# A change to a kernel

A Trainium2 kernel in raw Bass. Each change is traced through the code before it is run; then its result is given, and at the end why.

## The inputs

From the reference program:

~~~python
D_MODEL = 1024
BATCH = 1
SEQ = 1024
DEPTH = 1
DEC_BATCH = 1
DEC_SEQ = 64
PAST_LEN = 512
CHUNK = 64
CONV_W = 4
D_RNN = 1024
RG_BLOCKS = 8
RG_BW = D_RNN // RG_BLOCKS
RG_C = 8.0
D_ML = 2 * D_MODEL
H_ML = 8
DH_IN = D_ML // H_ML
DK = 128
DV = 256
D_FF = 4 * D_MODEL
EPS = 1e-6
IN_SIZES = (D_RNN, D_RNN, D_ML, D_ML, H_ML, H_ML, D_MODEL, D_MODEL)
D_IN_TOTAL = 2 * D_RNN + 2 * D_ML + 2 * H_ML + 2 * D_MODEL
kernel_name = 'hawk_mlstm_parallel_streaming_step'
~~~

The reference program's inputs, by name, type and shape:

~~~text
x_prompt: float32 [1, 1024, 1024]
x_sample: float32 [1, 64, 1024]
state_rglru_conv: float32 [1, 1, 3, 1024]
state_rglru_h: float32 [1, 1, 1024]
state_mlstm_conv: float32 [1, 1, 3, 2048]
state_mlstm_C: float32 [1, 1, 8, 256, 128]
state_mlstm_n: float32 [1, 1, 8, 128]
state_mlstm_m: float32 [1, 1, 8]
norm_mix: float32 [1, 1024]
w_in: float32 [1, 1024, 8208]
b_if: float32 [1, 16]
conv_rglru_w: float32 [1, 4, 1024]
conv_rglru_b: float32 [1, 1024]
rglru_wa: float32 [1, 8, 128, 128]
rglru_ba: float32 [1, 1024]
rglru_wx: float32 [1, 8, 128, 128]
rglru_bx: float32 [1, 1024]
rglru_lambda: float32 [1, 1024]
conv_mlstm_w: float32 [1, 4, 2048]
conv_mlstm_b: float32 [1, 2048]
mlstm_wq: float32 [1, 8, 256, 128]
mlstm_wk: float32 [1, 8, 256, 128]
mlstm_wv: float32 [1, 8, 256, 256]
w_branch_a: float32 [1, 1024, 1024]
w_branch_b: float32 [1, 2048, 1024]
w_out: float32 [1, 1024, 1024]
norm_mlp: float32 [1, 1024]
w_mlp_up: float32 [1, 1024, 4096]
w_mlp_down: float32 [1, 4096, 1024]
norm_final: float32 [1024]
~~~

## The kernel

This version passes the check below. Parts that the changes do not touch are left out, as marked.

~~~python
from contextlib import ExitStack
import numpy as np
import concourse.bass as bass
from concourse import mybir
F32 = mybir.dt.float32
F32R = mybir.dt.float32r
ACT = mybir.ActivationFunctionType
ALU = mybir.AluOpType
P = 128
D_MODEL = 1024
SEQ = 1024
DEC_SEQ = 64
# ... lines 13 to 22 left out
KB = D_MODEL // P
# ... lines 24 to 27 left out
TILES = 3
TW = COLS // TILES
BANK = 512
# ... lines 31 to 50 left out
GROUPS = D_FF // D_MODEL
# ... lines 52 to 71 left out
LAST_TILES = [(0, 512), (512, 904), (904, COLS)]
LAST_W = max(hi - lo for lo, hi in LAST_TILES)
POOL_BLOCKS = (4, 4, 2)
LAST_BANKS = 4
W_LAST = W_END - 2 * KB
HALF = (COLS + TAIL + 1) // 2
HT = HALF // 2
FIRST, SECOND = slice(0, HALF), slice(COLS - HALF, COLS)
NEW = slice(HALF, COLS)
DUP = 2 * HALF - COLS
FORMS = 7
B11, T1, T2, B21, T3, B22, T4 = range(FORMS)
P5, P6, P2, P7, P1, P3, P4 = range(1, FORMS + 1)
OPERAND = {P1: B11, P5: T1, P6: T2, P2: B21, P7: T3, P3: B22, P4: T4}
UP_GROUPS = GROUPS
DOWN_GROUPS = GROUPS - 1
# ... lines 88 to 94 stand in the diff
    def put(v, f, j):
        nonlocal count
        count += 1
        at[v, f, j] = count
    for n in range(KB):
        for f in first_blocks[n // 4]:
            put(0, f, n % 4)
    for f in (T3, B22, T4):
        for j in range(4):
            put(0, f, j)
    for v in range(1, DOWN_GROUPS + 1):
        for f in range(FORMS):
            for half in range(2):
                put(v, f, half)
    return at, count
HI_AT, HI_LAST = form_counts(((B11, T1), (B21, T2)))
LO_AT, LO_LAST = form_counts(((B11, T1), (T2, B21)))
STORED = {B11: 0, T3: 1, B21: 2, B22: 3, T1: 4, T2: 5, T4: 6}
WSLOTS = 4
STAGES = 3
# ... lines 115 to 123 left out
S_COLS = S_M0 + 1
XC, R, I, TH, G, SQ, H, GG = range(8)
# ... lines 126 to 134 left out
def build(nc, x_t, small_d, rowmask_d, w_d, c0_d, rows_d, mixa_d, y_d, conv_d, hlast_d, c_d, n_d, m_d):
    outer = ExitStack()
    sb_in = lambda st, name, shape, dt=F32: st.enter_context(nc.sbuf_tensor(name, shape, dt))
    sb = lambda name, shape, dt=F32: sb_in(outer, name, shape, dt)
    sem = lambda name: outer.enter_context(nc.semaphore(name))
    ps = outer.enter_context(nc.psum_tensor("ps", [P, 8, BANK], F32))
    slot_a, slot_b = ps[:, 0:3, 0:TW], ps[:, 3:6, 0:TW]
# ... lines 142 to 145 left out
    with ExitStack() as st:
        low = [[sb_in(st, f"form{f}_{part}", [P, 4, HALF], F32R) for part in ("hi", "lo")] for f in range(4)]
# ... lines 148 to 150 left out
    acc = sb("acc", [P, KB, COLS])
# ... lines 152 to 154 left out
    small = sb("small", [P, S_COLS])
# ... lines 156 to 198 left out
    with ExitStack() as st:
        act_hi = sb_in(st, "act_hi", [P, KB, COLS], F32R)
        act_lo = sb_in(st, "act_lo", [P, KB, COLS], F32R)
        tmp = sb_in(st, "tmp", [P, 4, COLS])
    with ExitStack() as st:
        high = [[sb_in(st, f"form{f}_{part}", [P, 4, HALF], F32R) for part in ("hi", "lo")] for f in range(4, FORMS)]
        stage = sb_in(st, "stage", [P, STAGES, 2 * HALF])
        hi3 = sb_in(st, "hi3", [P, CHUNK], F32R)
        lo3 = sb_in(st, "lo3", [P, CHUNK], F32R)
        sb_in(st, "gap0", [P, 2 * KB * COLS - 3 * 8 * HALF - STAGES * 2 * HALF - 2 * CHUNK])
# ... lines 209 to 212 left out
        snap1 = sb_in(st, "snap1", [P, HALF])
        sb_in(st, "gap2", [P, COLS - CHUNK - HALF])
        snap2 = sb_in(st, "snap2", [P, HALF])
# ... lines 216 to 226 left out
    sq = tmp[:, 0, 0:2 * LAST_W].rearrange("p (a c) -> p a c", a=2)
    acc_flat = acc[:].rearrange("p a c -> p (a c)")
    def quarters(t, first, n):
        return t[:, first * HALF:(first + n) * HALF].rearrange("p (f c) -> p f c", f=n)
    hid_q = [quarters(stage[:].rearrange("p a c -> p (a c)"), 0, 4), quarters(acc_flat, 3, 4)]
    hid_t = [quarters(acc_flat, 0, 3), quarters(acc_flat, 7, 3)]
    raw11, raw12, raw21 = w_raw[:, 0, :], w_raw[:, 1, :], rstd[:, 0:CHUNK]
    raw22s = [rstd[:, CHUNK:2 * CHUNK], raw22[:]]
    w_his = [w_hi[:, 0, :], w_hi[:, 1, :], hi2[:], hi3[:]]
    w_los = [w_lo[:, 0, :], w_lo[:, 1, :], lo2[:], lo3[:]]
    pairs = [ps[:, 2 * j:2 * j + 2, 0:HT] for j in range(4)]
    snap4 = small[:, 0:HALF]
    def as2(ap):
        return ap.rearrange("p (a b) -> p a b", a=2)
    kz = bc[:, 2, :]
    vt3 = vt[:].rearrange("p (c v) -> p c v", v=VW)
    conv1, conv2 = vt[:, 0:COLS], vt[:, COLS:2 * COLS]
    s_small, s_rowmask, s_raw0, s_raw1 = sem("small_in"), sem("rowmask_in"), sem("raw0_in"), sem("raw1_in")
    s_raw = [s_raw0, s_raw1]
    s_x = [sem(f"x_in{j}") for j in range(KB)]
    s_whi, s_wlo = sem("chunk_hi"), sem("chunk_split")
    s_chunk = sem("chunk_multiplied")
    s_drA, s_drB = sem("slot_a_drained"), sem("slot_b_drained")
# ... lines 250 to 254 left out
    s_sq, s_ssum, s_norm, s_std, s_rstd, s_nhi, s_nlo = [sem(n) for n in (
# ... lines 256 to 282 left out
    g_in = [sem(f"row_in{j}") for j in range(2)]
    g_gb, g_u = [sem(f"early_gb_in{j}") for j in range(2)], sem("early_gb_scaled")
    s_fill = [sem(f"early_gb_stored{j}") for j in range(2)]
    o_e, o_t, o_st = sem("res_scaled_half"), sem("res_combined"), sem("res_stored")
# ... lines 287 to 289 left out
    w_add, v_hi, v_lo = sem("weights_combined"), sem("weight_form_hi"), sem("weight_form_split")
    s_mm, s_snap, s_q = sem("product_done"), sem("partial_copied"), sem("quarter_out")
    h_step, h_add = sem("hid_step"), sem("mixer_step")
    h_st = [sem(f"hid_stored{j}") for j in range(2)]
    h_in = [sem(f"hid_in{j}") for j in range(STAGES)]
    f_mm, f_prod, f_acc, f_gain = [sem("final_" + n) for n in ("mm", "product", "added", "gain")]
    f_yv, f_yp = sem("final_y_dve"), sem("final_y_pool")
    gb_d = nc.dram_tensor("early_gb", (2, P, COLS), F32, kind="Internal").ap()
    x2_d = nc.dram_tensor("residual", (KB, P, COLS), F32, kind="Internal").ap()
    forms_d = nc.dram_tensor("hid_forms", (DOWN_GROUPS * FORMS, P, 4, HALF), F32, kind="Internal").ap()
    hid_d = nc.dram_tensor("hid", (KB, P, COLS), F32, kind="Internal").ap()
    block = outer.enter_context(nc.Block())
    def as3(ap):
        return ap.rearrange("p (a b) -> p a b", a=TILES)
    def blk(t, n):
        if isinstance(n, int):
            return t[:, n, :]
        return t[:, bass.ds(n, 1), :].rearrange("p a c -> p (a c)")
    def gain(n):
        return small[:, S_GAIN + n:S_GAIN + n + 1]
    def gain3(n):
        if isinstance(n, int):
            return small[:, S_GAIN + 2 * KB + n:S_GAIN + 2 * KB + n + 1]
        return small[:, bass.ds(n + S_GAIN + 2 * KB, 1)]
    def gain2(n):
        if isinstance(n, int):
            return small[:, S_GAIN + KB + n:S_GAIN + KB + n + 1]
        return small[:, bass.ds(n + S_GAIN + KB, 1)]
    def weights_at(group, r):
        if isinstance(group, int) and group < UP_GROUPS:
            first, second = W_MLP + 32 * group + 2 * r, W_MLP + 32 * group + 2 * (r + 4)
        else:
            first = 32 * group + (W_MLP - 32 * UP_GROUPS + 16 + 4 * r)
            second = first + 2
        return first, second
    def index(group, r, product):
        q = FORMS * 4 * group + FORMS * r + product
        if isinstance(group, int) and 4 * group + r == UNITS - 1 and product in (P3, P4):
            q -= 1
        return q
    def slot_of(group, r, product):
        if isinstance(group, int):
            return index(group, r, product) % WSLOTS
        return (FORMS * r + product) % WSLOTS
    def bank(group, r, product):
        return pairs[slot_of(group, r, product)]
    def hid_out(group, r):
        rows = 4 + 2 * (r % 2)
        if isinstance(group, int) and group == UP_GROUPS - 1:
            return acc[:, rows, FIRST], acc[:, rows, SECOND], acc[:, rows + 1, FIRST], acc[:, rows + 1, SECOND]
        return [hid_q[r % 2][:, j, :] for j in range(4)]
    def hid_free(group, r):
        if isinstance(group, int) and group == UP_GROUPS - 1:
            return [(h_st[s], 32 * 6 + (16 if r >= 2 and s == r % 2 else 0)) for s in range(2)]
        if isinstance(group, int) and group == 0 and r < 2:
            return []
        return [(h_st[r % 2], 64 * group + 32 * (r // 2))]
    def following(group, r):
# ... lines 348 to 353 stand in the diff
    def rg_free(kind, i, half):
        done, count = rg_drained(kind, i, half)
        return done, count - 1
    def down_weights(c):
        if c < 2:
            return w_his[c], w_los[c]
        if c < 10:
# ... lines 361 to 364 left out
    def last_rstd(lo, hi, blocks):
        return rstd[:, lo:hi].rearrange("p (a c) -> p a c", a=1).broadcast_to([P, blocks, hi - lo])
# ... lines 367 to 370 left out
    def _(sp):
        sp.dma_start(small[:], small_d).then_inc(s_small, 16)
# ... lines 373 to 376 left out
        def fetch(j, c, at):
            src = w_d[at:at + 1] if isinstance(at, int) else w_d[bass.ds(sp.snap(at), 1)]
# ... lines 379 to 403 left out
        for first, end, at in ORDER:
            more(first, end, at)
        def raw(dst, n, inc):
            src = w_d[n:n + 1] if isinstance(n, int) else w_d[bass.ds(sp.snap(n), 1)]
            sp.dma_start(dst, src.rearrange("a p m -> p (a m)")).then_inc(inc, 16)
        def late22_11(group, r):
            u, start = 4 * group + r, isinstance(group, int) and group == 0
            first, second = weights_at(group, r)
            if start and r < 2:
                sp.wait_ge(*((s_ssum, 2 * KB - 1) if r else (s_nlo, 2 * KB)))
            else:
                sp.wait_ge(v_lo, FORMS * (u - 2) + P4 + 1)
# ... lines 416 to 421 left out
        def late21_12(group, r):
            u, start = 4 * group + r, isinstance(group, int) and group == 0
            first, second = weights_at(group, r)
            if not (start and r == 0):
                sp.wait_ge(v_lo, index(group, r, P7) - FORMS + 1)
# ... lines 427 to 436 left out
        def up_weights(group):
            for r in range(4):
                u = 4 * group + r
                first = 32 * group + (W_MLP + 2 * r)
                sp.wait_ge(v_lo, index(group, r, P4) - 2 * FORMS + 1)
# ... lines 442 to 444 left out
                sp.wait_ge(v_lo, index(group, r, P7) - FORMS + 1)
# ... lines 446 to 448 left out
        def stage_free(n):
            s = n % STAGES
            if n < STAGES:
                sp.wait_ge(h_st[0], 32 * 6)
            elif n - STAGES < 2 * FORMS * DOWN_GROUPS:
                v, f, half = (n - STAGES) // (2 * FORMS) + 1, (n - STAGES) % (2 * FORMS) // 2, (n - STAGES) % 2
                sp.wait_ge(s_nlo, LO_AT[v, f, half])
            else:
                sp.wait_ge(s_nlo, n - STAGES - 2 * FORMS * DOWN_GROUPS + (LO_LAST + 1))
            return stage[:, s, :], h_in[s]
        def pieces(v, first, end):
            for n in range(first, end):
                f, half = n // 2, n % 2
                dst, inc = stage_free(piece(v, f, half))
                src = forms_d[FORMS * (v - 1) + STORED[f], :, 2 * half:2 * half + 2, :]
                sp.dma_start(dst, src.rearrange("p j c -> p (j c)")).then_inc(inc, 16)
        def last_pieces(first, end):
# ... lines 466 to 474 stand in the diff
        sp.wait_ge(r_cs, 2 * KB)
        sp.wait_ge(m_cs2, 4 * HEADS)
        sp.dma_start(conv_d, cso[:]).then_inc(s_out, 16)
        sp.wait_ge(r_hs, 2 * KB)
        sp.dma_start(hlast_d, hso[:]).then_inc(s_out, 16)
        sp.wait_ge(m_no, 2 * HEADS)
        sp.dma_start(n_d, nso[:]).then_inc(s_out, 16)
        sp.wait_ge(w_dve, ROWS_DVE)
        sp.dma_start(m_d, mso[:]).then_inc(s_out, 16)
        for group in range(UP_GROUPS - 1, ALL_GROUPS):
# ... lines 485 to 494 stand in the diff
                    pieces(v - 1, 3, 5)
                elif r == 1 and v > 1:
                    pieces(v - 1, 13, 14)
# ... lines 498 to 507 stand in the diff
                sp.wait_ge(w_add, 4 * UNITS - 1 + c)
            else:
                sp.wait_ge(s_wlo, W_MLP + c - 1)
            raw(w_raw[:, c % 2, :], W_LAST + c, (r_raw11, r_raw12)[c % 2])
        for t, (lo, hi) in enumerate(LAST_TILES):
            for done, js in ((f_yv, slice(POOL_BLOCKS[t], KB)), (f_yp, slice(0, POOL_BLOCKS[t]))):
                sp.wait_ge(done, t + 1)
                sp.dma_start(y_d[js, :, lo:hi].rearrange("j p c -> p j c"), acc[:, js, lo:hi]).then_inc(s_out, 16)
        sp.wait_ge(s_out, 16 * (4 + 2 * TILES))
        sp.wait_ge(m_cout, 32 * HEADS + 16)
    @block.gpsimd
    def _(pool):
# ... lines 520 to 537 left out
        def lo(group, r, product, src):
            q, s = index(group, r, product), slot_of(group, r, product)
            pool.wait_ge(v_hi, q + 1)
            nc.gpsimd.tensor_tensor(w_los[s], src, w_his[s].bitcast(F32), ALU.subtract).then_inc(v_lo, 1)
        def combine(out, a, b, op):
            nc.gpsimd.tensor_tensor(out, a, b, op).then_inc(w_add, 1)
        def sum1(group, r):
# ... lines 545 to 547 left out
            combine(wsum[:], raw21, raw22s[r % 2], ALU.add)
# ... lines 549 to 552 left out
        def sum2(group, r):
            pool.wait_ge(v_lo, index(group, r, P5) + 1)
            combine(wsum[:], wsum[:], raw11, ALU.subtract)
        def sum4(group, r):
            pool.wait_ge(r_raw12, 16 * (4 * group + r) + 16)
            pool.wait_ge(v_lo, index(group, r, P6) + 1)
            combine(wsum[:], raw12, wsum[:], ALU.subtract)
        def unit(group, r, final=False):
            n = following(group, r)
            sum4(group, r)
            lo(group, r, P7, raw21)
            if not final:
                lo(group, r, P1, raw11)
            lo(group, r, P3, wsum[:])
            if not final:
                pool.wait_ge(v_lo, index(group, r, P3) + 1)
                sum1(*n)
            lo(group, r, P4, raw22s[r % 2])
            if not final:
# ... lines 572 to 575 left out
                lo(*n, P2, raw12)
        pool.wait_ge(v_hi, 1)
        nc.gpsimd.tensor_tensor(w_los[0], raw11, w_his[0].bitcast(F32), ALU.subtract).then_inc(v_lo, 1)
        pool.wait_ge(s_nlo, LO_AT[0, T2, 2])
# ... lines 580 to 584 left out
        pool.wait_ge(s_nlo, LO_AT[0, T2, 3])
        lo(0, 0, P6, wsum[:])
        lo(0, 0, P2, raw12)
# ... lines 588 to 593 left out
        for c in range(2 * KB):
            hi_c, lo_c = down_weights(c)
            if c == 0:
                pool.wait_ge(s_mm, index(ALL_GROUPS - 1, 3, P2) + 1)
            elif c == 1:
                pool.wait_ge(s_mm, index(ALL_GROUPS - 1, 3, P7) + 1)
            elif c == 6:
                pool.wait_ge(s_mm, index(ALL_GROUPS - 1, 3, P3) + 1)
            elif c == 10:
                pool.wait_ge(s_nlo, LO_LAST + KB)
            elif c == 13:
                pool.wait_ge(s_mm, PRODUCTS)
# ... lines 606 to 609 left out
        for t, (lo, hi) in enumerate(LAST_TILES):
# ... lines 611 to 613 left out
            nc.gpsimd.tensor_tensor(y, y, last_rstd(lo, hi, POOL_BLOCKS[t]), ALU.mult).then_inc(f_yp, 1)
    @block.tensor
    def _(pe):
        def product(slot, blocks, rhs_hi, rhs_lo, before=None, done=None):
            last_k = len(blocks) - 1
            for k, (chunk, ws, off, last) in enumerate(blocks):
# ... lines 620 to 623 left out
                hi, lo = w_hi[:, ws, off:off + P], w_lo[:, ws, off:off + P]
# ... lines 625 to 630 left out
                elif k == last_k and done is not None:
                    mm.then_inc(done, 1)
# ... lines 633 to 650 left out
        def rg(i, first=False):
            for half in range(2):
# ... lines 653 to 657 left out
                product(at[XR], pick(c), *U, before=(lambda k: pe.wait_ge(s_nlo, k + 1)) if start else None)
# ... lines 659 to 700 left out
        def head(h):
# ... lines 702 to 704 left out
            product(0, [(c0, 0, 0, False), (None, 0, P, False)], *C,
                    before=lambda k: pe.wait_ge(m_clo, 2 * h + k + 1), done=s_k_mm)
# ... lines 707 to 723 left out
            def scores(c):
# ... lines 725 to 730 left out
                nc.tensor.transpose(ps[:, 2 + 3 * (c % 2), 0:P], kz[:, k0:k0 + CH],
                                    small[:, S_ID:S_ID + P]).then_inc(m_s_mm, 1)
# ... lines 733 to 776 left out
            for m in range(KB):
# ... lines 778 to 780 left out
                product(m % 2, [(first, ws, off, False), (None, ws, off + P, m % 2 == 1)], *Y,
                        before=lambda k: pe.wait_ge(m_ylo, 2 * h + k + 1), done=s_bb)
# ... lines 783 to 789 left out
        def wo(i):
            for half in range(2):
                pe.wait_ge(s_dr[half], (A_WO, B_WO)[half] + i)
                product(half, full(W_OUT + 4 * i + 2 * half), *A, before=lambda k: pe.wait_ge(s_nlo, KB + k + 1))
        loop(pe, KB // 2, wo)
        def multiply(group, r, product, ready):
            s, f, out = slot_of(group, r, product), OPERAND[product], bank(group, r, product)
            pe.wait_ge(v_lo, index(group, r, product) + 1)
            for k in range(4):
                if ready is not None and ready(f, k) is not None:
                    pe.wait_ge(s_nlo, ready(f, k))
# ... lines 801 to 806 left out
        def mean_square(group, r):
            b = 2 * slot_of(group, r, P4)
            pe.wait_ge(s_ssum, 2 * KB - 1)
            if r == 1:
                nc.tensor.matmul(ps[:, b, :], ones[:], tmp[:, 3, 0:BANK], start=True, stop=True)
                nc.tensor.matmul(ps[:, b + 1, :], ones[:], tmp[:, 3, BANK:2 * BANK], start=True, stop=True)\
                    .then_inc(s_norm, 1)
            else:
                nc.tensor.matmul(ps[:, b, 0:COLS - 2 * BANK], ones[:], tmp[:, 3, 2 * BANK:COLS], start=True, stop=True)\
                    .then_inc(s_norm, 1)
        def unit(group, r, ready, ready_next, final=False):
            u = 4 * group + r
            start = isinstance(group, int) and group == 0
            if not (start and r == 0):
                pe.wait_ge(s_q, QUARTERS * u - 2)
# ... lines 822 to 824 left out
            if not (start and r == 0):
                pe.wait_ge(s_q, QUARTERS * u - 1)
            multiply(group, r, P2, ready)
            if not (start and r == 0):
                pe.wait_ge(s_q, QUARTERS * u)
            multiply(group, r, P7, ready)
            pe.wait_ge(s_q, QUARTERS * u + 2)
            if not final:
                multiply(group, r, P1, ready_next)
            if start and r in (1, 2):
                pe.wait_ge(s_q, QUARTERS * u + 3)
                mean_square(group, r)
            multiply(group, r, P3, ready)
            pe.wait_ge(s_q, QUARTERS * u + 3)
            if start and r in (1, 2):
                pe.wait_ge(n2_dr, r + 1)
            multiply(group, r, P4, ready)
# ... lines 842 to 845 left out
        def group_of(group, first, following_first=None, final=False):
# ... lines 847 to 850 left out
        pe.wait_ge(v_lo, 1)
        for k in range(4):
            pe.wait_ge(s_nlo, LO_AT[0, B11, k])
            w_h, w_l = (w[:, k * P:(k + 1) * P] for w in (w_his[0], w_los[0]))
            for n, (l, x) in enumerate(((w_h, form[B11][0]), (w_h, form[B11][1]), (w_l, form[B11][0]))):
# ... lines 856 to 861 left out
        with pe.Fori(1, UP_GROUPS - 1) as group:
            group_of(group, None)
        group_of(UP_GROUPS - 1, None, by_pair(1))
        for group in range(UP_GROUPS, ALL_GROUPS):
            v = group - UP_GROUPS + 1
            group_of(group, by_pair(v), by_pair(v + 1), final=group == ALL_GROUPS - 1)
        def norm_tile(t):
            lo, hi = LAST_TILES[t]
            pe.wait_ge(s_ssum, 2 * KB - 1 + KB * t + KB)
            if t >= 2:
                pe.wait_ge(s_std, 1 + t - 1)
            nc.tensor.matmul(ps[:, 6 + t % 2, 0:hi - lo], ones[:], tmp[:, 1, lo:hi], start=True, stop=True)\
                .then_inc(s_norm, 1)
        pe.wait_ge(s_q, QUARTERS * UNITS - 2)
        for t, (lo, hi) in enumerate(LAST_TILES):
            for n in range(KB):
# ... lines 878 to 884 stand in the diff
                        pe.wait_ge(s_wlo, W_MLP + c + 1)
                    if q == 0:
                        pe.wait_ge(s_nlo, LO_LAST + k + 1)
                    wk_hi, wk_lo = (x[:, (k % 4) * P:(k % 4 + 1) * P] for x in down_weights(c))
                    x_hi, x_lo = (last_x[:, k, part, lo:hi] for part in range(2))
                    for m, (l, x) in enumerate(((wk_hi, x_hi), (wk_hi, x_lo), (wk_lo, x_hi))):
                        mm = nc.tensor.matmul(out, l, x, start=(k == 0 and m == 0), stop=(k == KB - 1 and m == 2))
# ... lines 892 to 894 left out
        norm_tile(TILES - 1)
    @block.scalar
    def _(act):
        def a(out, in_, f, inc, **kw):
            nc.scalar.activation(out, in_, f, **kw).then_inc(inc, 1)
# ... lines 900 to 913 left out
        a(rcol[:], ps[:, 6, 0:NCH], ACT.Sqrt, s_std, scale=1.0 / D_MODEL, bias=eps_c[:, 0:1])
        for t in range(TILES):
            act.wait_ge(n_bc, t + 1)
            a(rstd[:, t * TW:(t + 1) * TW], ps[:, 6 + t % 2, 0:TW], ACT.Copy, n_out)
# ... lines 918 to 929 left out
        def ga_store(n, i, half):
            act.wait_ge(*rg_drained(GA, i, half))
            dst = mixa_d[n:n + 1] if isinstance(n, int) else mixa_d[bass.ds(n, 1)]
            act.dma_start(dst.rearrange("a p c -> p (a c)"), acc[:, H, :]).then_inc(ga_st, 16)
# ... lines 934 to 981 left out
        for half in range(2):
# ... lines 983 to 987 left out
        def ao(i, half, last=False):
# ... lines 989 to 991 left out
            dst = mixa_d[bass.ds(n, 1)].rearrange("a p c -> p (a c)")
            act.wait_ge(s_dr[half], (A_AO, B_AO)[half] + i + 1)
            act.dma_start(dst, ga[:, half, :]).then_inc(ao_st[half], 16)
# ... lines 995 to 1036 left out
        for half in range(2):
# ... lines 1038 to 1104 left out
        def load(dram, n, dst, inc):
            act.dma_start(dst, dram[bass.ds(n, 1)].rearrange("a p c -> p (a c)")).then_inc(inc, 16)
        for n in range(KB):
# ... lines 1108 to 1122 left out
            if n in (2, 3):
                act.wait_ge(s_nlo, KB + n + 1)
# ... lines 1125 to 1128 left out
        act.wait_ge(s_nlo, KB + KB)
        for half in range(2):
# ... lines 1131 to 1139 left out
        def combined_hi(n):
            half, scratch = n % 2, tmp[:, n % 2, 0:HALF]
            if n < 4:
                act.wait_ge(o_t, n + 1)
                half_hi(T1, n, scratch, n)
            else:
                act.wait_ge(o_t, 2 * (n - 4) + 6)
                a(form[T2][0][:, n - 4, :], scratch, ACT.Copy, s_nhi)
        def keep(n):
            act.dma_start(x2_d[n], acc[:, n, :]).then_inc(o_st, 16)
        def scaled_half(n):
            a(tmp[:, n % 2, 0:HALF], acc[:, n - 4, SECOND], ACT.Copy, o_e, scale=gain2(n - 4))
        def wo(n):
            half = n % 2
            act.wait_ge(s_dr[half], (A_WO, B_WO)[half] + n // 2 + 1)
            half_hi(B11 if n < 4 else B21, n % 4, acc[:, n, FIRST], n)
# ... lines 1156 to 1160 left out
            if n + 2 < KB:
                act.wait_ge(s_nlo, LO_AT[0, T1 if n < 4 else T2, n % 4])
                load(x_t, n + 2, tmp[:, half, :], g_in[half])
        for n in range(KB - 1):
            wo(n)
        def copy1(u, x):
            a(as2(snap1[:]), x, ACT.Copy, s_snap)
# ... lines 1168 to 1175 left out
        half_hi(B21, 3, acc[:, KB - 1, FIRST], KB - 1)
# ... lines 1177 to 1180 left out
        act.wait_ge(s_nlo, LO_AT[0, T2, 3])
# ... lines 1182 to 1185 left out
        for j in range(4):
            a(t4_f[:, j, :], acc[:, j, SECOND], ACT.Copy, o_e, scale=gain2(j))
        keep(KB - 1)
        def norm_out(r):
            b = 2 * slot_of(0, r, P4)
            act.wait_ge(s_norm, 1 + r)
            for src, lo, hi in (((ps[:, b, :], 0, BANK), (ps[:, b + 1, :], BANK, 2 * BANK)) if r == 1 else
                                ((ps[:, b, 0:COLS - 2 * BANK], 2 * BANK, COLS),)):
                a(tmp[:, 3, lo:hi], src, ACT.Identity, n2_dr, scale=1.0 / D_MODEL, bias=eps_c[:, 0:1])
        def t3_hi():
            for j in range(4):
                act.wait_ge(o_t, 12 + j + 1)
                a(form[T3][0][:, j, :], t4_f[:, j, :], ACT.Copy, s_nhi)
        def b22_hi():
            for j in range(4):
                half_hi(B22, j, acc[:, 4 + j, SECOND], 4 + j)
        def t4_hi():
            for j in range(4):
                act.wait_ge(o_t, 16 + 2 * j + 2)
                a(form[T4][0][:, j, :], t4_f[:, j, :], ACT.Copy, s_nhi)
        def store(group, r):
            act.wait_ge(h_step, 8 * (4 * group + r) + 8)
            for src, first, n in ((hid_q[r % 2], 0, 4), (hid_t[r % 2], 4, 3)):
                dst = forms_d[bass.ds(FORMS * group + first, n)][:, :, r, :]
                act.dma_start(dst.rearrange("f p c -> p f c"), src).then_inc(h_st[r % 2], 16)
        def store_last(r):
            act.wait_ge(h_step, 8 * 4 * (UP_GROUPS - 1) + 4 * r + 4)
            rows = slice(4 + 2 * (r % 2), 6 + 2 * (r % 2))
            act.dma_start(hid_d[r:KB:4].rearrange("b p c -> p b c"), acc[:, rows, :]).then_inc(h_st[r % 2], 16)
        def staged_hi(v, f):
            for half in range(2):
                n = piece(v, f, half)
                act.wait_ge(h_in[n % STAGES], 16 * (n // STAGES) + 16)
                a(form[f][0][:, 2 * half:2 * half + 2, :].rearrange("p j c -> p (j c)"), stage[:, n % STAGES, :],
                  ACT.Copy, s_nhi)
        def last_hi(first):
            for b in range(first, first + 2):
                n = piece(DOWN_GROUPS + 1, 0, 0) + b
                act.wait_ge(h_in[n % STAGES], 16 * (n // STAGES) + 16)
# ... lines 1225 to 1232 stand in the diff
            u, n = 4 * group + r, following(group, r)
            between = between if between is not None else (lambda step: None)
            act.wait_ge(w_add, 4 * u + 2)
            w_form(group, r, P7, raw21)
            between(0)
            if not final:
                act.wait_ge(r_raw11, 16 * u + 32)
                w_form(group, r, P1, raw11)
            between(1)
            act.wait_ge(w_add, 4 * u + 4)
            w_form(group, r, P3, wsum[:])
            between(2)
            act.wait_ge(r_raw22[r % 2], 32 * group + (16 * (r // 2) + 16))
            w_form(group, r, P4, raw22s[r % 2])
            between(3)
            if not final:
# ... lines 1249 to 1253 left out
                copy1(u + 1, bank(group, r, P1))
# ... lines 1255 to 1258 left out
                w_form(*n, P2, raw12)
                between(6)
        act.wait_ge(w_add, 2)
        w_form(0, 0, P7, raw21)
# ... lines 1263 to 1267 left out
        w_form(0, 0, P3, wsum[:])
        act.wait_ge(r_raw22[0], 16)
        w_form(0, 0, P4, raw22s[0])
# ... lines 1271 to 1275 left out
        copy1(1, bank(0, 0, P1))
# ... lines 1277 to 1279 left out
        w_form(0, 1, P2, raw12)
        def stored(group, r):
            def between(step):
                if step == 3:
                    store(group, r)
                if step == 5 and isinstance(group, int) and group == 0 and r < 2:
# ... lines 1286 to 1292 left out
        with act.Fori(1, UP_GROUPS - 1) as group:
            up_group(group)
        def late(group, r):
            v = group - UP_GROUPS + 1
            def between(step):
                if step == 3 and group == UP_GROUPS - 1:
# ... lines 1299 to 1302 left out
                if step == 3 and (group, r) == (UP_GROUPS, 0):
                    store_last(3)
                if r == 2 and step == 6:
                    if v + 1 <= DOWN_GROUPS:
                        staged_hi(v + 1, B11)
                    else:
                        last_hi(0)
                if r == 3:
                    f = {1: T1, 2: T2, 3: B21, 4: T3, 6: B22}.get(step)
                    if v + 1 <= DOWN_GROUPS:
                        if f is not None:
                            act.wait_ge(s_mm, index(group, r, {1: P5, 2: P6, 3: P2, 4: P7, 6: P3}[step]) + 1)
                            staged_hi(v + 1, f)
                    elif step in (1, 2, 3):
                        act.wait_ge(s_mm, index(group, r, {1: P5, 2: P6, 3: P2}[step]) + 1)
                        last_hi(2 * step)
                if r == 0 and step == 0 and v >= 1:
                    act.wait_ge(s_mm, index(group, r, P5))
                    staged_hi(v, T4)
            return between
        for group in range(UP_GROUPS - 1, ALL_GROUPS):
# ... lines 1324 to 1333 stand in the diff
            act.wait_ge(s_sq, 2 * KB + q + 1)
            a(acc[:, n, lo:hi], acc[:, n, lo:hi], ACT.Copy, f_gain, scale=gain3(n))
        def last_std(t):
            lo, hi = LAST_TILES[t]
            act.wait_ge(s_norm, 3 + t + 1)
            nc.scalar.activation(rstd[:, lo:hi], ps[:, 6 + t % 2, 0:hi - lo], ACT.Sqrt, scale=1.0 / D_MODEL,
                                 bias=eps_c[:, 0:1]).then_inc(s_std, 1)
        for t in range(TILES):
# ... lines 1342 to 1345 left out
        last_std(TILES - 1)
    @block.vector
    def _(dve):
        V = nc.vector
        def stt(out, in0, scalar, in1, op0, op1, inc):
            V.scalar_tensor_tensor(out, in0, scalar, in1, op0, op1).then_inc(inc, 1)
        def tt(out, in0, in1, op, inc):
            V.tensor_tensor(out, in0, in1, op).then_inc(inc, 1)
# ... lines 1354 to 1356 left out
        lam = small[:, S_RG + 7:S_RG + 13 * KB:13]
        c = [c8[:, j, :] for j in range(8)]
        steps = [
            lambda: V.scalar_tensor_tensor(c[1], lam, -1.0, lam, ALU.mult, ALU.max),
            lambda: V.tensor_scalar(c[3], c[2], 2.0, None, ALU.add),
# ... lines 1362 to 1365 left out
        ] + [
            (lambda k=k: V.scalar_tensor_tensor(c[7], c[7], 1.0 / k, c[6], ALU.add, ALU.mult))
            for k in (13, 11, 9, 7, 5, 3)
        ] + [
            lambda: V.scalar_tensor_tensor(c[3], c[7], 1.0, c[5], ALU.add, ALU.mult),
            lambda: V.tensor_tensor(c[4], c[1], lam, ALU.subtract),
            lambda: V.tensor_scalar(c[4], c[4], -RG_C / 2, None, ALU.mult),
            lambda: V.scalar_tensor_tensor(c[0], c[3], -2 * RG_C, c[4], ALU.mult, ALU.add),
        ]
        steps[0]().then_inc(s_spv, 1)
        def rest(slot, dst, inc):
            tt(as3(dst), slot, as3(rstd[:]), ALU.mult, inc)
        for j in range(KB):
            dve.wait_ge(s_nhi, j + 1)
            stt(u_lo[:, j, :], acc[:, j, :], gain(j), u_hi[:, j, :].bitcast(F32), ALU.mult, ALU.subtract, s_nlo)
            dve.wait_ge(s_sq, j + 1)
            if j:
                if j >= 2:
                    dve.wait_ge(s_ssum, j - 1)
                tt(p0[:, 2, :], p0[:, 2, :], p0[:, j % 2, :], ALU.add, s_ssum)
# ... lines 1386 to 1388 left out
        ident = small[:, S_ID:S_ID + P]
# ... lines 1390 to 1396 left out
        for k, step in enumerate(steps[1:]):
            dve.wait_ge(s_spv, k + 1)
            step().then_inc(s_spv, 1)
        dve.wait_ge(s_spv, len(steps))
        dve.wait_ge(s_const_dve, 1)
        dve.wait_ge(n_out, TILES)
        def tails(pre, n, inc):
            o = cso[:, bass.ds(n, 1), :].rearrange("p a s -> p (a s)")
            V.tensor_copy(o[:, 0:TAIL], pre[:, SEQ:SEQ + TAIL]).then_inc(inc, 1)
            V.tensor_copy(o[:, TAIL:], pre[:, COLS:COLS + TAIL]).then_inc(inc, 1)
        def convolve(i, half):
            n, at = 2 * i + half, RG_SLOT[half][XR]
            V.tensor_copy(rp[:], small[:, bass.ds(13 * n + S_RG, 13)]).then_inc(r_rp, 1)
# ... lines 1410 to 1548 left out
        for first, end in ((0, MASK), (MASK + 1, EE)):
            V.memset(acc[:, first:end, :], 0.0).then_inc(s_zero, 1)
        def xm(h, chunk, drained, between=lambda step: None):
# ... lines 1552 to 1585 left out
        V.tensor_copy(ecol[:].rearrange("p r c h -> p (r c h)"), ps[:, 6, 0:2 * NCH * HEADS]).then_inc(w_col, 1)
# ... lines 1587 to 1592 left out
        def head(h, last):
# ... lines 1594 to 1596 left out
            V.tensor_copy(csm[:, DV:], small[:, bass.ds(h + S_N0, 1)]).then_inc(m_cs, 1)
# ... lines 1598 to 1676 left out
            def add(m):
# ... lines 1678 to 1682 left out
            done = 0
            if not last:
                done = 5
# ... lines 1686 to 1696 left out
        def gate_out(n):
            dve.wait_ge(s_chunk, W_GB + 2 * (n - 4) + 2)
            rest(slots[n % 2], tmp[:, GATE_ROW[n], :], s_dr[n % 2])
        def merge(n):
            gate = tmp[:, GATE_ROW[n], :]
# ... lines 1702 to 1707 left out
            dve.wait_ge(g_in[n % 2], 16 * (n // 2) + 16)
            tt(gate, gate, tmp[:, MIXA_ROW[n], :], ALU.add, g_mix)
            dve.wait_ge(g_mix, n + 1)
            dve.wait_ge(s_nhi, KB + n + 1)
            tt(act_lo[:, n, :], gate, act_hi[:, n, :].bitcast(F32), ALU.subtract, s_nlo)
        merge(0)
        merge(1)
        dve.wait_ge(s_nlo, KB + 2)
# ... lines 1716 to 1720 left out
        dve.wait_ge(s_nlo, KB + 5)
        gate_out(6)
        merge(5)
        dve.wait_ge(s_nlo, KB + 6)
# ... lines 1725 to 1727 left out
        V.memset(tmp[:, 3, :], 0.0).then_inc(s_zero, 1)
        dve.wait_ge(s_zero, 5)
        def lo_scaled(f, j, src, n):
            dve.wait_ge(s_nhi, HI_AT[0, f, j])
            stt(form[f][1][:, j, :], src, gain2(n), form[f][0][:, j, :].bitcast(F32), ALU.mult, ALU.subtract, s_nlo)
        def lo_plain(f, j, src):
            dve.wait_ge(s_nhi, HI_AT[0, f, j])
            tt(form[f][1][:, j, :], src, form[f][0][:, j, :].bitcast(F32), ALU.subtract, s_nlo)
        def res_ssum(n):
            dve.wait_ge(s_sq, KB + n + 1)
            tt(tmp[:, 3, :], tmp[:, 3, :], tmp[:, 2, :], ALU.add, s_ssum)
            dve.wait_ge(s_ssum, KB - 1 + n + 1)
        def wo(n):
            half, scratch, j = n % 2, tmp[:, n % 2, 0:HALF], n % 4
            dve.wait_ge(s_chunk, W_OUT + 2 * n + 2)
            dve.wait_ge(g_in[half], 64 + 16 * (n // 2) + 16)
            tt(as3(acc[:, n, :]), slots[half], as3(tmp[:, half, :]), ALU.add, s_dr[half])
            dve.wait_ge(s_dr[half], (A_WO, B_WO)[half] + n // 2 + 1)
            if n < 4:
                tt(scratch, acc[:, n, SECOND], acc[:, n, FIRST], ALU.subtract, o_t)
                lo_scaled(B11, j, acc[:, n, FIRST], n)
                dve.wait_ge(o_t, n + 1)
                lo_scaled(T1, j, scratch, n)
            else:
                dve.wait_ge(o_e, j + 1)
                stt(scratch, acc[:, n, SECOND], gain2(n), scratch, ALU.mult, ALU.subtract, o_t)
                dve.wait_ge(o_t, 4 + 2 * j + 1)
                stt(scratch, acc[:, j, FIRST], gain2(j), scratch, ALU.mult, ALU.add, o_t)
                dve.wait_ge(o_t, 4 + 2 * j + 2)
                lo_plain(T2, j, scratch)
                lo_scaled(B21, j, acc[:, n, FIRST], n)
# ... lines 1759 to 1761 left out
        for j in range(4):
            dve.wait_ge(o_e, 4 + j + 1)
            stt(t4_f[:, j, :], acc[:, 4 + j, SECOND], gain2(4 + j), t4_f[:, j, :], ALU.mult, ALU.subtract, o_t)
        for j in range(4):
            dve.wait_ge(o_t, 12 + j + 1)
            lo_plain(T3, j, t4_f[:, j, :])
        def combine4(j):
            dve.wait_ge(s_nlo, LO_AT[0, T3, j])
            stt(t4_f[:, j, :], acc[:, j, FIRST], gain2(j), t4_f[:, j, :], ALU.mult, ALU.add, o_t)
            dve.wait_ge(o_t, 16 + 2 * j + 1)
            stt(t4_f[:, j, :], acc[:, 4 + j, FIRST], gain2(4 + j), t4_f[:, j, :], ALU.mult, ALU.subtract, o_t)
        def relu2(ap, count):
            dve.wait_ge(s_q, count)
            stt(ap, ap, 0.0, ap, ALU.max, ALU.mult, h_step)
        def mm_done(group, r, product):
            dve.wait_ge(s_mm, index(group, r, product) + 1)
# ... lines 1778 to 1783 stand in the diff
            dve.wait_ge(s_q, QUARTERS * u + 1)
            tt(as2(snap4), bank(group, r, P5), as2(snap2[:]), ALU.add, s_q)
        def quarter(group, r, product, out, part, count):
            mm_done(group, r, product)
            dve.wait_ge(s_q, QUARTERS * (4 * group + r) + count)
            tt(as2(out), bank(group, r, product), as2(part), ALU.add, s_q)
        def hid11(group, r, out):
            quarter(group, r, P2, out, snap1[:], 2)
            relu2(out, QUARTERS * (4 * group + r) + 3)
        def hid22(group, r, out):
            quarter(group, r, P7, out, snap4, 2)
            quarter(group, r, P7, snap2[:], snap2[:], 1)
            relu2(out, QUARTERS * (4 * group + r) + 4)
        def hid12(group, r, out):
            quarter(group, r, P3, out, snap4, 2)
            relu2(out, QUARTERS * (4 * group + r) + 6)
        def hid21(group, r, out):
            quarter(group, r, P4, out, snap2[:], 5)
            relu2(out, QUARTERS * (4 * group + r) + 7)
        def hid_combine(out, x, y, op):
            tt(out, x, y, op, h_step)
        def up_unit(group, r, extra=None):
            u = 4 * group + r
            q, t = hid_out(group, r), hid_t[r % 2]
            extra = extra if extra is not None else (lambda step: None)
            partials(group, r)
            for stored_hid, count in hid_free(group, r):
                dve.wait_ge(stored_hid, count)
# ... lines 1812 to 1816 left out
            if isinstance(group, int) and u == 0:
                dve.wait_ge(o_st, 16 * KB)
# ... lines 1819 to 1823 left out
            hid_combine(t[:, 1, :], q[1], q[0], ALU.add)
# ... lines 1825 to 1828 left out
        def first_extra(step):
            if step == 0:
                for j in range(4):
                    lo_scaled(B22, j, acc[:, 4 + j, SECOND], 4 + j)
            if step == 1:
                for j in range(4):
                    combine4(j)
                for j in range(4):
                    dve.wait_ge(o_t, 16 + 2 * j + 2)
                    lo_plain(T4, j, t4_f[:, j, :])
        up_unit(0, 0, first_extra)
        def recip(step):
            w = slice(step * COLS // 3, (step + 1) * COLS // 3)
            dve.wait_ge(n2_dr, 3)
            V.reciprocal(tmp[:, 3, w], tmp[:, 3, w]).then_inc(s_rstd, 1)
# ... lines 1844 to 1849 left out
        with dve.Fori(1, UP_GROUPS - 1) as group:
            up_group(group)
        def staged_lo(v, f):
            for half in range(2):
                n = piece(v, f, half)
                dve.wait_ge(s_nhi, HI_AT[v, f, half])
                tt(form[f][1][:, 2 * half:2 * half + 2, :].rearrange("p j c -> p (j c)"), stage[:, n % STAGES, :],
                   form[f][0][:, 2 * half:2 * half + 2, :].rearrange("p j c -> p (j c)").bitcast(F32),
                   ALU.subtract, s_nlo)
        def last_lo(first):
            for b in range(first, first + 2):
                n = piece(DOWN_GROUPS + 1, 0, 0) + b
                dve.wait_ge(s_nhi, HI_LAST + b + 1)
# ... lines 1863 to 1937 stand in the diff
        def last_block(t, n):
            lo, hi = LAST_TILES[t]
            q = KB * t + n
# ... lines 1941 to 1949 stand in the diff
            dve.wait_ge(s_sq, 2 * KB + q + 1)
            if n:
                dve.wait_ge(s_ssum, 2 * KB - 1 + q)
            tt(tmp[:, 1, lo:hi], tmp[:, 1, lo:hi], sq[:, q % 2, 0:hi - lo], ALU.add, s_ssum)
        def last_recip(t):
            lo, hi = LAST_TILES[t]
            dve.wait_ge(s_std, 1 + t + 1)
            V.reciprocal(rstd[:, lo:hi], rstd[:, lo:hi]).then_inc(s_rstd, 1)
        def last_y(t):
            lo, hi = LAST_TILES[t]
            dve.wait_ge(f_gain, KB * t + KB)
            dve.wait_ge(s_rstd, 4 + t + 1)
            y = acc[:, POOL_BLOCKS[t]:, lo:hi]
            tt(y, y, last_rstd(lo, hi, KB - POOL_BLOCKS[t]), ALU.mult, f_yv)
        for t in range(TILES):
# ... lines 1965 to 1974 left out
        last_ssum(TILES - 1, KB - 1)
        last_recip(TILES - 1)
        last_y(TILES - 1)
    outer.close()
def kernel(**inputs):
# ... lines 1980 to 2026 left out
    small = np.zeros((P, S_COLS), f32)
    small[:, S_ID:S_ID + P] = np.eye(P, dtype=f32)
    key, query = np.arange(P)[:, None], np.arange(P)[None, :]
    small[:, S_MASK:S_MASK + P] = np.where(key <= query, 0.0, -1e30)
# ... lines 2031 to 2080 left out
~~~

## The check

Each version is built for the chip and then run in the instruction-level simulator with its race detector on. The run must end, and the outputs must be finite and agree with the reference within bounds. A version can fail by a data race, a semaphore race, a deadlock, NaN or inf, wrong values, a read of memory that it has not written, or a refusal by the build. The simulator fills memory that was never written with NaN and refuses most reads of bytes that still belong to an earlier tile.

## Change 1, to the kernel above

~~~diff
--- before.py
+++ after.py
@@ -88,7 +88,7 @@
 ALL_GROUPS = UP_GROUPS + DOWN_GROUPS
 UNITS = 4 * ALL_GROUPS
 PRODUCTS = FORMS * UNITS
-ADDS = 8
+ADDS = 4
 QUARTERS = 7
 def form_counts(first_blocks):
     at, count = {}, 2 * KB
@@ -348,6 +348,9 @@
         return (group, r + 1) if r < 3 else (group + 1, 0)
     def piece(v, f, half):
         return 2 * FORMS * (v - 1) + 2 * f + half
+    def ring(q):
+        n = 2 * FORMS * DOWN_GROUPS + KB + q
+        return stage[:, n % STAGES, :], h_in[n % STAGES], 16 * (n // STAGES) + 16
     def rg_drained(kind, i, half):
         slot = RG_SLOT[half][kind]
         return s_dr[slot], (A_RG, B_RG)[slot] + 5 * i + RG_DRAINED[half][kind]
@@ -466,9 +469,6 @@
             for n in range(first, end):
                 dst, inc = stage_free(piece(DOWN_GROUPS + 1, 0, 0) + n)
                 sp.dma_start(dst[:, 0:COLS], hid_d[n]).then_inc(inc, 16)
-        def residual(first):
-            sp.dma_start(acc[:, first:first + 4, :], x2_d[first:first + 4].rearrange("j p c -> p j c"))\
-                .then_inc(g_in[first // 4], 16)
         weights(0)
         with sp.Fori(1, UP_GROUPS - 1) as group:
             up_weights(group)
@@ -485,10 +485,6 @@
             v = group - UP_GROUPS + 2
             for r in range(4):
                 late22_11(group, r)
-                if (group, r) == (UP_GROUPS - 1, 2):
-                    sp.wait_ge(h_st[1], 32 * 6)
-                    sp.wait_ge(o_st, 16 * KB)
-                    residual(0)
                 if r == 3 and v <= DOWN_GROUPS:
                     pieces(v, 0, 3)
                 elif r == 0 and v > 1:
@@ -498,10 +494,6 @@
                 late21_12(group, r)
                 if r == 0 and v > 1:
                     pieces(v - 1, 5, 13)
-                if (group, r) == (UP_GROUPS, 2):
-                    sp.wait_ge(h_st[0], 32 * 6 + 32)
-                    sp.wait_ge(h_st[1], 32 * 6 + 32)
-                    residual(4)
         last_pieces(0, KB)
         for c in range(2 * KB):
             if c < 2:
@@ -878,7 +870,7 @@
                 q = KB * t + n
                 out = ps[:, q % LAST_BANKS, 0:hi - lo]
                 if q >= LAST_BANKS:
-                    pe.wait_ge(f_prod, q - LAST_BANKS + 1)
+                    pe.wait_ge(f_prod, 2 * (q - LAST_BANKS) + 1)
                 for k in range(KB):
                     c = 2 * n + k // 4
                     if t == 0 and k % 4 == 0:
@@ -1225,8 +1217,8 @@
                 a(last_x[:, b, 0, :], stage[:, n % STAGES, 0:COLS], ACT.Copy, s_nhi)
         def free1(group, r):
             u = 4 * group + r
-            if isinstance(group, int) and group >= UP_GROUPS:
-                act.wait_ge(h_add, ADDS * (u - 4 * UP_GROUPS) + 4)
+            if isinstance(group, int) and group > UP_GROUPS:
+                act.wait_ge(h_add, ADDS * (u - 4 * UP_GROUPS - 4) + 2)
             else:
                 act.wait_ge(s_q, QUARTERS * u + 3)
         def unit(group, r, between=None, final=False):
@@ -1324,10 +1316,20 @@
             for r in range(4):
                 unit(group, r, late(group, r), final=(group, r) == (ALL_GROUPS - 1, 3))
         nc.scalar.activation(warm[:], eps_c[:], ACT.Sqrt).then_inc(s_warm, 1)
+        def residual(q):
+            lo, hi = LAST_TILES[q // KB]
+            dst, inc, count = ring(q)
+            act.dma_start(dst[:, 0:hi - lo], x2_d[q % KB, :, lo:hi]).then_inc(inc, 16)
+        act.wait_ge(o_st, 16 * KB)
+        act.wait_ge(s_nlo, LO_LAST + KB)
+        for q in range(STAGES):
+            residual(q)
         def final(t, n):
             lo, hi = LAST_TILES[t]
             q = KB * t + n
             act.wait_ge(f_acc, q + 1)
+            if q + STAGES < KB * TILES:
+                residual(q + STAGES)
             if q >= 2:
                 act.wait_ge(s_ssum, 2 * KB - 1 + q - 1)
             a(sq[:, q % 2, 0:hi - lo], acc[:, n, lo:hi], ACT.Square, s_sq)
@@ -1778,6 +1780,8 @@
         def partials(group, r):
             u = 4 * group + r
             mm_done(group, r, P6)
+            if isinstance(group, int) and group >= UP_GROUPS:
+                dve.wait_ge(s_q, QUARTERS * u)
             dve.wait_ge(s_snap, u + 1)
             tt(as2(snap2[:]), bank(group, r, P6), as2(snap1[:]), ALU.add, s_q)
             mm_done(group, r, P5)
@@ -1863,75 +1867,81 @@
                 tt(last_x[:, b, 1, :], stage[:, n % STAGES, 0:COLS], last_x[:, b, 0, :].bitcast(F32), ALU.subtract, s_nlo)
         def operands(group, r, step):
             v = group - UP_GROUPS + 2
-            if r == 3 and step == 0:
-                if v <= DOWN_GROUPS:
-                    staged_lo(v, T1)
-                    staged_lo(v, T2)
-                else:
-                    last_lo(2)
-                    last_lo(4)
-            if r == 3 and step == 1:
-                if v <= DOWN_GROUPS:
-                    staged_lo(v, B21)
-                else:
-                    last_lo(6)
-            if r == 3 and step == 2 and v <= DOWN_GROUPS:
-                staged_lo(v, T3)
-            if r == 3 and step == 3 and v <= DOWN_GROUPS:
-                staged_lo(v, B22)
-            if r == 2 and step == 3:
-                if v <= DOWN_GROUPS:
-                    staged_lo(v, B11)
-                else:
-                    last_lo(0)
-            if r == 0 and step == 0 and v > 1:
-                staged_lo(v - 1, T4)
+            if v <= DOWN_GROUPS:
+                f = {(2, 5): B11, (3, 0): T1, (3, 1): T2, (3, 3): B21, (3, 4): T3}.get((r, step))
+                if f is not None:
+                    staged_lo(v, f)
+            else:
+                first = {(2, 5): 0, (3, 0): 2, (3, 1): 4, (3, 2): 6}.get((r, step))
+                if first is not None:
+                    last_lo(first)
+            if v > 1 and r == 0 and step in (1, 2):
+                staged_lo(v - 1, (B22, T4)[step - 1])
         for r in range(4):
             group = UP_GROUPS - 1
             q = hid_out(group, r)
             operands(group, r, 0)
             partials(group, r)
+            operands(group, r, 1)
             for stored_hid, count in hid_free(group, r):
                 dve.wait_ge(stored_hid, count)
             hid11(group, r, q[0])
-            operands(group, r, 1)
+            operands(group, r, 2)
             hid22(group, r, q[3])
-            operands(group, r, 2)
+            operands(group, r, 3)
             dve.wait_ge(h_step, 8 * 4 * group + 4 * r + 1)
             hid12(group, r, q[1])
-            operands(group, r, 3)
+            operands(group, r, 4)
             dve.wait_ge(h_step, 8 * 4 * group + 4 * r + 2)
             hid21(group, r, q[2])
-        def mixer_add(u, done, part, half, n):
-            dve.wait_ge(h_add, ADDS * (u - 4 * UP_GROUPS) + done)
+            operands(group, r, 5)
+        def direct(group, r, product, n, half, part, count, over):
+            mm_done(group, r, product)
+            dve.wait_ge(s_q, QUARTERS * (4 * group + r) + max(count, over))
+            tt(as2(acc[:, n, (FIRST, SECOND)[half]]), bank(group, r, product), as2(part), ALU.add, s_q)
+        def mixed(u, part, half, n, count, done):
+            dve.wait_ge(s_q, QUARTERS * u + count)
             if half:
                 tt(acc[:, n, NEW], acc[:, n, NEW], part[:, DUP:HALF], ALU.add, h_add)
             else:
                 tt(acc[:, n, FIRST], acc[:, n, FIRST], part, ALU.add, h_add)
-            dve.wait_ge(h_add, ADDS * (u - 4 * UP_GROUPS) + done + 1)
-        def mixed(u, part, half, n, count, done):
-            dve.wait_ge(s_q, QUARTERS * u + count)
-            tt(part, part, tmp[:, 3, (FIRST, SECOND)[half]], ALU.mult, h_add)
-            mixer_add(u, done, part, half, n)
-        for group in range(UP_GROUPS, ALL_GROUPS):
+            dve.wait_ge(h_add, ADDS * (u - 4 * UP_GROUPS - 4) + done)
+        group = UP_GROUPS
+        for r in range(4):
+            u = 4 * group + r
+            operands(group, r, 0)
+            partials(group, r)
+            for j in range(2):
+                dve.wait_ge(h_st[j], 32 * 6 + (32 if r >= 2 else 0))
+            operands(group, r, 1)
+            direct(group, r, P2, 2 * r, 0, snap1[:], 2, 0)
+            operands(group, r, 2)
+            direct(group, r, P7, 2 * r + 1, 1, snap4, 2, 0)
+            quarter(group, r, P7, snap2[:], snap2[:], 1)
+            operands(group, r, 3)
+            direct(group, r, P3, 2 * r, 1, snap4, 2, 3)
+            operands(group, r, 4)
+            direct(group, r, P4, 2 * r + 1, 0, snap2[:], 5, 4)
+            operands(group, r, 5)
+        for group in range(UP_GROUPS + 1, ALL_GROUPS):
             for r in range(4):
                 u, part1, part2 = 4 * group + r, snap1[:], snap2[:]
-                if group == UP_GROUPS and r % 2 == 0:
-                    dve.wait_ge(g_in[r // 2], 144)
                 operands(group, r, 0)
                 partials(group, r)
+                operands(group, r, 1)
                 quarter(group, r, P2, part1, part1, 2)
                 mixed(u, part1, 0, 2 * r, 3, 1)
-                operands(group, r, 1)
+                operands(group, r, 2)
                 quarter(group, r, P7, part1, snap4, 2)
                 quarter(group, r, P7, part2, part2, 1)
-                mixed(u, part1, 1, 2 * r + 1, 4, 3)
-                operands(group, r, 2)
+                mixed(u, part1, 1, 2 * r + 1, 4, 2)
+                operands(group, r, 3)
                 quarter(group, r, P3, snap4, snap4, 2)
-                mixed(u, snap4, 1, 2 * r, 6, 5)
-                operands(group, r, 3)
+                mixed(u, snap4, 1, 2 * r, 6, 3)
+                operands(group, r, 4)
                 quarter(group, r, P4, part2, part2, 5)
-                mixed(u, part2, 0, 2 * r + 1, 7, 7)
+                mixed(u, part2, 0, 2 * r + 1, 7, 4)
+                operands(group, r, 5)
         dve.wait_ge(s_mm, PRODUCTS)
         V.memset(tmp[:, 1, :], 0.0).then_inc(s_zero, 1)
         dve.wait_ge(s_zero, 6)
@@ -1941,9 +1951,13 @@
             dve.wait_ge(f_mm, q + 1)
             if q:
                 dve.wait_ge(f_acc, q)
-            tt(tmp[:, 2, lo:hi], ps[:, q % LAST_BANKS, 0:hi - lo], tmp[:, 3, lo:hi], ALU.mult, f_prod)
-            dve.wait_ge(f_prod, q + 1)
-            tt(acc[:, n, lo:hi], acc[:, n, lo:hi], tmp[:, 2, lo:hi], ALU.add, f_acc)
+            x2, inc, count = ring(q)
+            tt(tmp[:, 2, lo:hi], ps[:, q % LAST_BANKS, 0:hi - lo], acc[:, n, lo:hi], ALU.add, f_prod)
+            dve.wait_ge(f_prod, 2 * q + 1)
+            tt(tmp[:, 2, lo:hi], tmp[:, 2, lo:hi], tmp[:, 3, lo:hi], ALU.mult, f_prod)
+            dve.wait_ge(f_prod, 2 * q + 2)
+            dve.wait_ge(inc, count)
+            tt(acc[:, n, lo:hi], tmp[:, 2, lo:hi], x2[:, 0:hi - lo], ALU.add, f_acc)
         def last_ssum(t, n):
             lo, hi = LAST_TILES[t]
             q = KB * t + n
~~~

### Trace

1. Hunks in order.
- ADDS 8→4: the `h_add` total per unit.
- `ring(q)`: stage slot, `h_in` semaphore and count.
- SP: `residual` and its two call sites go, with their `h_st` and `o_st` waits.
- PE: the `f_prod` wait becomes 2(q-4)+1.
- ACT: `free1` thresholds change; `residual(q)` DMAs from x2_d into `stage` are added.
- DVE `partials`: an `s_q` wait is added.
- DVE `operands`: steps are respread over 0 to 5.
- DVE `direct` is new; `mixed` drops its multiply.
- DVE `last_block`: PSUM+acc, times tmp row 3, plus x2.

2. Counts of `s_q` in the direct group. Per unit: `partials` gives +1 (snap2) and +2 (snap4), direct P2 +3, direct P7 +4, quarter P7 into snap2 +5, direct P3 +6, direct P4 +7. That equals QUARTERS = 7. Does direct P3 wait for P2's write of the columns shared by FIRST and SECOND? `max(count, over)` = 3, so yes. P4 waits 5, which covers P7's write at 4 and snap2 at 5. Row and half pairs match the old `mixed` calls: (2r,0), (2r+1,1), (2r,1), (2r+1,0). The shared columns get the same full sum from either half.

3. Snap reuse. Next unit's `partials` writes snap2, which direct P4 read; the new `dve.wait_ge(s_q, QUARTERS * u)` orders it. snap1 is rewritten by ACT `copy1` after `free1`. For group UP_GROUPS that is s_q 7u+3, after P2's read, and P7 there no longer writes snap1. For later groups the wait is h_add 4(u-4UP-4)+2, after the P7 mix. The increments run 1,2,3,4 per unit, starting at zero in group UP_GROUPS+1, so the counts agree.

4. Do direct writes hit acc rows still being stored? Three groups of `store` put 192 = 32*6 on each `h_st`. `store_last` adds 16 each, two per parity, reaching 192+32. Direct r<2 writes rows 0 to 3 after 192, when hid_t and hid_q[1] are stored. Rows 4 to 7 at r>=2 wait for +32, and `store_last(3)` is issued in ACT's unit (UP_GROUPS,0). That closes both the overlap and the ordering.

5. PSUM slots. P1 reuses P5's slot after +2, P3 reuses P6's after at least +2, P4 reuses P2's after +3, next P5 reuses P7's after 7(u+1)-2 = +5, next P2 follows +6, next P7 follows +7. The P1 slot's release lies in lines left out and unchanged. In the final part, block q reuses bank q%4 after 2(q-4)+1, the first operation of block q-4, which is the only one to read PSUM. It has a single PSUM input.

6. Does the respread of `operands` deadlock? The `s_nlo` order stays B11, T1, T2, B21, T3, B22, T4, as `form_counts` requires. B22 low now falls at r=0 step 1. Piece 13 (T4, second half) waits for n=10, B22's first half. DVE reaches that after `partials`, which besides `s_q` 7u and `s_snap` u+1 needs P5 and P6. Their forms T1 and T2 were finished in (3,0) and (3,1), and their weights in the previous unit. B22's high part was made by ACT at r=3 step 6, before ACT blocks on T4. PE's P3 then finds B22 and P4 finds T4 at step 2. SP issues `late22_11(g,1)` before piece 13, needing earlier `v_lo` and `w_add` counts. No cycle shows. For the last pieces, 42 waits for n=39 (B22 second half, v=3), done at (0,1). `last_lo` at (2,5),(3,0),(3,1),(3,2) follows `last_hi`, whose waits are on P5, P6 and P2. This closes too.

7. Ring counts. q=0 gives n = 42+8+0 = 50, slot 2, count 16*16+16 = 272; n=47 gave 256. q=1 gives n=51, slot 0; q=2 gives n=52, slot 1. A middle trip, q=10: n=60, slot 0, issued after f_acc >= 8, when DVE has finished q=7 (n=57, slot 0). The last, q=23: n=73, slot 1, after f_acc 21, which covers q=20 (n=70). DVE waits `inc, count` before reading. So residual against residual, and against `last_lo` (by `s_nlo` LO_LAST+KB), is ordered. x2_d is complete by `o_st` 16*KB.

8. Does anybody else hold `stage` from then on? The down weights do not fit in the four weight slots: 16 chunks are split, and PE reads all of them again for t=1 and t=2, while the loading waits stand only under `t == 0`. Pool's waits show what each chunk overwrites. c=0 waits for P2, c=1 for P7, and c=6 for P3, whose operand is B22. Chunks 2 to 5 follow P7, whose operand is T3. A form pair has 2*4*HALF words per partition, enough for four chunks of 512 hi + 512 lo, so 2 to 5 fit T3 and 6 to 9 fit B22. c=13 waits for `PRODUCTS`, which frees T4. c=10 waits for `pool.wait_ge(s_nlo, LO_LAST + KB)`.

9. What does that last count free? It marks the last `last_lo`, whose inputs are `stage` and last_x. last_x stays live as the final moving operand, so the bytes released are `stage`. It has three rows of 2*HALF words, each over 1024, for exactly three chunks, 10, 11 and 12, and c=13 starts the next wait. The body of `down_weights` for c >= 10 is left out, so the placement is inferred from this wait and the sizes, not read. The diff does not change those lines.

10. Then the clash. Pool, after `s_nlo` LO_LAST+KB, writes chunks 10 to 12 into stage rows. ACT, after the same count, issues `residual(0..2)` into stage rows 2, 0, 1. No semaphore orders the two writers. PE reads chunk 10 for block n=5 of t=0 and again at t=1 and t=2, while ACT reloads the rows after each `f_acc`. DVE may also read weights in place of x2. The old code kept the residual in acc and never touched `stage` there.

11. Arithmetic otherwise. (ps+acc)*tmp3+x2 equals the old sum of scaled parts plus x2. tmp row 2 is guarded by f_acc q, f_prod 2q+1 and 2q+2. No fault there.

12. Weighing. The main protocol, counts and deadlock checks close. The one open place is the residual ring in `stage` against weight chunks 10 to 12, which share the release count and have no order between them. The race detector should meet this unordered write pair before any output is compared; wrong values would rank second. The doubt left is the unseen placement in `down_weights`. The forecast is a data race.

Verdict before the run: it fails with a data race (chance of passing: 19 in 100).

### Result

The version failed with a data race.

~~~text
RaceCondition: Single-core race (core 0)
WRITE(last_w3) without proper synchronization with prior op WRITE(stage) that updates hid_in0 to 304, but this WRITE only waited on hid_in0 >= 272. The prior op is SDMA packets on HWDGE queue of Activation (qActDynamicHW) engines 0,1,2,3,4,5,6,7,8,9,10,11,12,13,14,15 (#128 on engine 0).
Prior Instruction I-11041 : ACT DMACopy wait:S[final_added]>=2 out=[dt.float32@stage_set:[[3288, 128], [1, 512]]] in=[dt.float32@residual_set+559104:[[1092, 128], [1, 512]]] queue=qActDynamicHW mode=Copy oob_is_err=True cce_op=AluOpType.bypass single_packet=False ant_dge_precooked=True  update:S[hid_in0]+=16
Current Instruction I-1350 :  PL TensorTensor wait:S[mlp_raw11]>=544 out=[dt.float32r@last_w3_set:[[3072, 128], [1, 512]]] in=[dt.float32@w_raw_set:[[1024, 128], [1, 512]], dt.float32@ones_set:[[128, 128], [0, 512]]] op=AluOpType.mult  update:S[chunk_hi]++1
~~~

## Trying a fix

Step 10 found this fault. `last_w3`, Pool's write waiting on `mlp_raw11` >= 544, lies over `stage`. `residual(4)`, issued at `final_added` >= 2, takes `hid_in0` to 304 there. Neither waits for the other. The ring needs storage outside the down weights, released by the last unit.

~~~diff
--- before.py
+++ after.py
@@ -350,6 +350,7 @@
         return 2 * FORMS * (v - 1) + 2 * f + half
     def ring(q):
-        n = 2 * FORMS * DOWN_GROUPS + KB + q
-        return stage[:, n % STAGES, :], h_in[n % STAGES], 16 * (n // STAGES) + 16
+        s = q % 2
+        loads = (2 * FORMS * DOWN_GROUPS + KB + STAGES - 1 - s) // STAGES + q // 2
+        return (snap4, tmp[:, 2, HALF:COLS])[s], h_in[s], 16 * loads + 16
     def rg_drained(kind, i, half):
         slot = RG_SLOT[half][kind]
@@ -1322,6 +1323,6 @@
             act.dma_start(dst[:, 0:hi - lo], x2_d[q % KB, :, lo:hi]).then_inc(inc, 16)
         act.wait_ge(o_st, 16 * KB)
-        act.wait_ge(s_nlo, LO_LAST + KB)
-        for q in range(STAGES):
+        act.wait_ge(s_zero, 6)
+        for q in range(2):
             residual(q)
         def final(t, n):
@@ -1329,6 +1330,6 @@
             q = KB * t + n
             act.wait_ge(f_acc, q + 1)
-            if q + STAGES < KB * TILES:
-                residual(q + STAGES)
+            if q + 2 < KB * TILES:
+                residual(q + 2)
             if q >= 2:
                 act.wait_ge(s_ssum, 2 * KB - 1 + q - 1)
@@ -1953,10 +1954,11 @@
                 dve.wait_ge(f_acc, q)
             x2, inc, count = ring(q)
-            tt(tmp[:, 2, lo:hi], ps[:, q % LAST_BANKS, 0:hi - lo], acc[:, n, lo:hi], ALU.add, f_prod)
+            prod = tmp[:, 2, 0:hi - lo]
+            tt(prod, ps[:, q % LAST_BANKS, 0:hi - lo], acc[:, n, lo:hi], ALU.add, f_prod)
             dve.wait_ge(f_prod, 2 * q + 1)
-            tt(tmp[:, 2, lo:hi], tmp[:, 2, lo:hi], tmp[:, 3, lo:hi], ALU.mult, f_prod)
+            tt(prod, prod, tmp[:, 3, lo:hi], ALU.mult, f_prod)
             dve.wait_ge(f_prod, 2 * q + 2)
             dve.wait_ge(inc, count)
-            tt(acc[:, n, lo:hi], tmp[:, 2, lo:hi], x2[:, 0:hi - lo], ALU.add, f_acc)
+            tt(acc[:, n, lo:hi], prod, x2[:, 0:hi - lo], ALU.add, f_acc)
         def last_ssum(t, n):
             lo, hi = LAST_TILES[t]
~~~

The ring becomes `snap4` and the tail of `tmp` row 2, 548 and 544 words for at most 512; products stay in that row's first 512. `s_zero` 6 follows `PRODUCTS` and the last `h_add`, so both are released. `hid_in0` and `hid_in1` have each reached 272, so both counts start at 288. Reloading follows `f_acc`. What remains is the left-out layout: something in the row's tail may still be live during t=0, or the shallower ring may meet an unseen ordering. Chance of passing: 84 in 100.

The patched version passed the check.

The run confirms a cure in the simulator; the patched version was not run on a chip. `residual` no longer touches bytes of `last_w3`, and the streaming stays. It gives up one of three residual slots, so one load fewer can be in flight. That the tail of `tmp` row 2 is free during t=0 rested on left-out layout; the passing run bears it out. No other printed place needs mending.

## Why change 1 failed

The rule that unordered writes to shared bytes race comes from the message, which also sets a write of `last_w3` against one of `stage`; the line that allocates `last_w3` is left out. In the first kernel `stage` received no DMA after the hid pieces, so the one wait on `s_nlo` sufficed.

A chip would be harmed: PE reads the weights again for t=1 and t=2 while ACT refills the rows, so no single wait on Pool would save them.

The trace in hindsight. The forecast was right, by the real cause. Steps 8 to 10 decided it. Step 9 inferred from the release count, the row size and the next wait at c=13 that chunks 10 to 12 lie in `stage`, since the body of `down_weights` is left out. The row step of 3072 words, 3*1024, in the message supports that inference.

Step 10 named the initial `residual(0..2)`; the reported pair is one refill later. Pool's count shows chunk 10: 28 units leave 448, and the even chunks 0 to 10 add 6*16. Step 7's 50, 272 and 73 recount correctly. Step 5 left the release of P1's slot to unprinted lines. The patched version keeps the other counts and passes, which agrees with step 12 that the ring was the one open place.

To carry over. When a change sends late data into a buffer that looks idle, find what else is allocated over its bytes and how long that is read, starting from the waits that release the buffer. A count that says the old contents are consumed may already be another engine's permission to write there.
